# A change to a kernel

A Trainium2 kernel in raw Bass. Each change is traced through the code before it is run; then its result is given, and at the end why.

## The inputs

From the reference program:

~~~python
D_MODEL = 1024
BATCH = 1
SEQ = 256
DEPTH = 1
HEAD_DIM_A = 64
N_HEADS_A = 8
WIDTH_A = N_HEADS_A * HEAD_DIM_A
DILATED_BRANCHES = ((128, 1), (512, 4), (2048, 16))
N_HEADS_B = 8
QK_NOPE_DIM = 64
QK_ROPE_DIM = 32
V_HEAD_DIM = 64
QK_HEAD_DIM_B = QK_NOPE_DIM + QK_ROPE_DIM
Q_LORA_RANK = 768
KV_LORA_RANK = 256
WIDTH_B = N_HEADS_B * V_HEAD_DIM
ROPE_THETA = 10000.0
MIX_WIDTH = WIDTH_A + WIDTH_B
D_FF = 4 * D_MODEL
REL_BUCKETS = 32
REL_MAX_DIST = 2048
Q_BLOCK = 128
EPS = 1e-6
IN_SPLITS = (WIDTH_A, WIDTH_A, WIDTH_A, Q_LORA_RANK, KV_LORA_RANK, QK_ROPE_DIM)
IN_WIDTH = sum(IN_SPLITS)
DEPTH_2 = 2
PLE_DIM = 256
N_HEADS = 16
HEAD_DIM = 64
ATT_DIM = N_HEADS * HEAD_DIM
NSA_KV_HEADS = 4
NSA_KV_DIM = NSA_KV_HEADS * HEAD_DIM
CMP_BLOCK = 32
CMP_STRIDE = 16
CMP_HIDDEN = 256
SEL_BLOCK = 64
SEL_TOPN = 16
WINDOW = 512
NSA_Q_BLOCK = 64
NSA_PROJ = ATT_DIM + 6 * NSA_KV_DIM + 3 * N_HEADS
MOBA_KV_HEADS = 4
MOBA_KV_DIM = MOBA_KV_HEADS * HEAD_DIM
MOBA_BLOCK = 256
def setup_inputs(seed=0):
    out = dict(first_inputs(seed))
    for name, value in second_inputs(seed + 1).items():
        if name != "x":
            out[name + "_2"] = value
    return out
def setup_inputs(seed=0):
    import zlib
    import numpy as np
    out = dict(_drawn_inputs(seed))
    spreads = {}
    factors = {'qnorm_a_g': 4.199,
     'knorm_a_g': 4.011,
     'cq_norm_g': 5.852,
     'ckv_norm_g': 3.437,
     'qnorm_b_g': 3.586,
     'knorm_b_g': 3.232,
     'ln_ple_2': 5.016,
     'a_q_norm_2': 6.274,
     'a_k_norm_2': 4.851,
     'a_ck_pos_2': 7.173,
     'kv_norm_2': 3.31,
     'k_norm_shared_2': 5.31,
     'b_q_norm_2': 5.324,
     'moe_b_group_2': 6.15,
     'moe_b_expert_2': 3.996}
    for name, (base, spread) in spreads.items():
        noise = np.random.default_rng([zlib.crc32(name.encode()), seed]).standard_normal(out[name].shape)
        drawn = base * np.exp(spread * noise) if base else spread * noise
        out[name] = jnp.asarray(drawn.astype(out[name].dtype))
    for name, factor in factors.items():
        out[name] = (out[name] * factor).astype(out[name].dtype)
    return out
~~~

## The kernel

This version passes the check below. Parts that the changes do not touch are left out, as marked.

~~~python
import math
import numpy as np
TOKENS, TILES, P = 256, 2, 128
D_MODEL, KB = 1024, 8
HEADS_A, DIM_A = 8, 64
Q_RANK, KV_RANK, NOPE, ROPE = 768, 256, 64, 32
DIM_B = NOPE + ROPE
IN_WIDTH = 3 * HEADS_A * DIM_A + Q_RANK + KV_RANK + ROPE
NSA_WIDTH = 1024 + 6 * 256 + 48
HEADS, KV_HEADS, DIM = 16, 4, 64
N_CMP, CMP_PAD = 15, 16
EXPERTS, GROUPS, PER_GROUP = 32, 4, 8
SPAN = 384
MASKED = -1e30
EPS = 1e-6
SLOTS, SLOT, PAIRS = 8, 1024, 4
UNITS, RAW, UNIT = 32, 3, 3072
SORTED, SORT_TILES, EXTRA = 512, 4, 3
BLOCKS, DEPTH = EXPERTS + EXTRA, 5
# ... lines 20 to 26 left out
TABLE_WIDTH = _at
# ... lines 28 to 34 stand in the diff
def route_table():
    t = np.zeros((P, ROUTE_WIDTH), np.float32)
    def put(name, value, rows=P):
        at, width = ROUTE[name]
        t[:rows, at:at + width] = value
# ... lines 40 to 43 left out
    below = (e[:, None] < e[None]).astype(np.float32)
    put("first", np.concatenate([below, below], 1), EXPERTS)
# ... lines 46 to 51 stand in the diff
    put("tile", 1.0 * np.arange(SORT_TILES)[None])
# ... lines 53 to 60 left out
def constant_table():
    t = np.zeros((P, TABLE_WIDTH), np.float32)
    def put(name, value, rows=P):
        at, width = TABLE[name]
        t[:rows, at:at + width] = value.reshape(rows, width)
# ... lines 66 to 79 left out
    put("spread", np.tile(np.eye(CMP_PAD, dtype=np.float32), (1, 8)), CMP_PAD)
# ... lines 81 to 92 left out
def build_program(nc, a, out):
# ... lines 94 to 97 left out
    ALU, ACT, AX = mybir.AluOpType, mybir.ActivationFunctionType, mybir.AxisListType
    ds = bass.ds
    ctx = ExitStack()
    def sb(name, shape, dt=F32):
        return ctx.enter_context(nc.sbuf_tensor(name, shape, dt))
    def sem(name):
        return ctx.enter_context(nc.semaphore(name))
    bank = ctx.enter_context(nc.psum_tensor("bank", [P, 8, 512], F32))
    region = -(-nc.sbuf_base // 32) * 32
    ring = sb("ring", [P, SLOTS * SLOT + PAIRS * 2 * SLOT])
    mix_at = -(-nc.sbuf_base // 32) * 32
    mix = sb("mix", [P, TILES, D_MODEL])
    toep = sb("toep", [P, HEADS_A, SPAN])
# ... lines 111 to 127 left out
    weight_parts = nc.alloc_sbuf_tensor_at("weight_parts", [P, PAIRS, 2, SLOT], F32R,
                                           offset=region + SLOTS * SLOT * 4)
# ... lines 130 to 133 left out
    embed_turned = junk[:, 0:512].rearrange("p (k n) -> p k n", k=2)
# ... lines 135 to 139 left out
        at, width = TABLE[name]
# ... lines 141 to 144 left out
    kb = arena[:, 6784:8320].rearrange("p (t n) -> p t n", t=TILES)
# ... lines 146 to 159 stand in the diff
    sorted_low = nc.alloc_sbuf_tensor_at("sorted_low", [P, KB, SORTED], F32R, offset=rows_at)
    acc = arena[:, KB * SORTED:KB * SORTED + SORT_TILES * D_MODEL]
# ... lines 162 to 185 left out
    probT_at = -(-nc.sbuf_base // 32) * 32
    probT = sb("probT", [P, 2, SPAN])
    neg_max = sb("neg_max", [P, 4, 2])
    total = sb("total", [P, 2, 8])
    share = sb("share", [P, 8])
    part = sb("part", [P, 8, 64])
    rope = sb("rope", [P, 8, TILES, 16])
    posf = sb("posf", [P, TILES])
    place_turned = nc.alloc_sbuf_tensor_at("place_turned", [P, SORT_TILES, TOKENS], F32R, offset=probT_at + 2048)
    rope_tmp = rows[:, 1, 0:512].rearrange("p (x h d) -> p x h d", x=4, h=8)
    rope_k = sb("rope_k", [P, TILES, ROPE])
    bias_row = mix[0:HEADS_A, 0, 0:SPAN]
    spare = toep[:, :, :].rearrange("p h n -> p (h n)")
# ... lines 199 to 210 left out
    rt = sb("rt", [P, TILES, 256])
    cw = sb("cw", [P, TILES, EXPERTS])
    routes = sb("routes", [P, ROUTE_WIDTH])
    chosen = sb("chosen", [P, TILES, EXPERTS])
    picks = sb("picks", [P, 2, TILES, EXPERTS])
    slot_of = sb("slot_of", [P, 2, TILES])
    counts = sb("counts", [EXPERTS, P])
    bounds = sb("bounds", [P, 2, EXPERTS])
    home = sb("home", [P, EXPERTS])
# ... lines 220 to 225 stand in the diff
    toep_dram = nc.dram_tensor("toep_dram", [HEADS_A * P * SPAN], F32).ap()
    x_loaded, table_loaded, small_loaded, stored = (
        sem(n) for n in ("x_loaded", "table_loaded", "small_loaded", "stored"))
# ... lines 229 to 247 left out
        sem(n) for n in ("scores_made", "biased", "maxed", "probs_made", "probs_turned", "probT_ready", "values_made",
                         "mixed"))
    OPEN = 2
    c_scores, c_scored, c_shifted, c_exped, c_probs, c_turned, cT_ready, c_values, c_taken = (
        sem(n) for n in ("c_scores", "c_scored", "c_shifted", "c_exped", "c_probs", "c_turned", "cT_ready",
                         "c_values", "c_taken"))
# ... lines 254 to 256 left out
        sem(n) for n in ("doubled", "cmp_turned", "blocks_made", "cmp_hid_made", "gelu_done"))
    cmp_out_made, cmp_rows_ready, kc_turned, kcT_ready, gates_ready = (
        sem(n) for n in ("cmp_out_made", "cmp_rows_ready", "kc_turned", "kcT_ready", "gates_ready"))
    blocks_cleared, hid_turned, hid_kept = sem("blocks_cleared"), sem("hid_turned"), sem("hid_kept")
    acc_cleared = sem("acc_cleared")
    logits_made, shifted, exped, cw_ready = (sem(n) for n in ("logits_made", "shifted", "exped", "cw_ready"))
    chosen_made, counted, counts_ready, slots_made, place_made = (
        sem(n) for n in ("chosen_made", "counted", "counts_ready", "slots_made", "place_made"))
    gathered, sorted_ready, shares_made, steps_ready, masks_ready = (
        sem(n) for n in ("gathered", "sorted_ready", "shares_made", "steps_ready", "masks_ready"))
# ... lines 267 to 272 stand in the diff
        sem(n) for n in ("ex_up", "ex_silu", "ex_hid", "ex_turned", "ex_kept", "ex_down", "ex_added"))
    acc_rounded, acc_split = sem("acc_rounded"), sem("acc_split")
    hid_made, bent, hid_scaled, hid_high, hid_ready, down_made, units_added = (
        sem(n) for n in ("hid_made", "bent", "hid_scaled", "hid_high", "hid_ready", "down_made", "units_added"))
    embed_landed, embed_made, embed_taken = (sem(n) for n in ("embed_landed", "embed_made", "embed_taken"))
# ... lines 278 to 286 left out
        at = next_place[0]
# ... lines 288 to 309 left out
        layer = len(unit_at) - 1
# ... lines 311 to 328 left out
        wide = [512] * (n_cols // 512)
# ... lines 330 to 378 left out
        counts = {}
        for engine in ("act", "dve"):
# ... lines 381 to 454 left out
    l_nsa_o = linear(a["a_w_out_2"][0], KB, D_MODEL, x_parts, h, "add")
    n_moe, t_moe = [None, None], [None, None]
    n_ple, t_ple, t_embed, l_gate = ([None, None] for _ in range(4))
    def moe_and_ple(layer):
        n_moe[layer] = norm([(h, rows, D_MODEL)])
        t_embed[layer] = turn(embed[:, layer], 2, [(embed_turned, None)])
        t_moe[layer] = turn(h, KB, [(turned_x, gains[f"ln_ffn{layer}"])])
# ... lines 462 to 480 left out
    l_moba_o = linear(a["b_w_out_2"][0], KB, D_MODEL, x_parts, h, "add")
# ... lines 482 to 488 left out
    def core(heads_here, at, gate=None, add=False):
# ... lines 490 to 513 left out
        for half in range(2):
# ... lines 515 to 544 left out
    def dve_link(dve, ins):
        dve_steps[0] += 1
        ins.then_inc(dve_step, 1)
        dve.wait_ge(dve_step, dve_steps[0])
# ... lines 549 to 561 left out
        for i, (src, dest, _, r) in enumerate(n["parts"]):
# ... lines 563 to 633 left out
    def wait_turned(eng, jobs):
        for engine, s in (("act", act_turned), ("dve", dve_turned)):
            n = max((j["counts"].get(engine, 0) for j in jobs), default=0)
            if n:
                eng.wait_ge(s, n)
# ... lines 639 to 645 left out
                        pe.wait_ge(took_sem(before["engine"]), before["took"])
# ... lines 647 to 670 left out
    def split_first(eng, jobs, engine, lo=0, hi=PAIRS):
        first = jobs[0]["splits"][0]
        for number in range(first + lo, min(first + hi, jobs[0]["end"] + 1)):
            split(eng, number, engine)
    def take_linear(eng, jobs, engine):
        for group in zip(jobs[0::2], jobs[1::2]):
            for number in group[0]["splits"]:
                if number + PAIRS <= group[0]["end"]:
                    split(eng, number + PAIRS, engine)
            for j in group:
                if j["engine"] != engine:
                    continue
                eng.wait_ge(lin_made, j["made"])
                if j["rooted"]:
                    eng.wait_ge(rooted, j["rooted"])
                src = bank[:, j["m"] % 4, 0:j["width"]]
                if j["kind"] == "add":
                    nc.vector.tensor_tensor(j["dest"], j["dest"], src, ALU.add).then_inc(dve_took, 1)
                elif j["kind"] == "gate":
                    nc.scalar.activation(j["dest"], src, ACT.Sigmoid, scale=j["scale"]).then_inc(act_took, 1)
                elif j["rooted"] and engine == "act":
                    nc.scalar.activation(j["dest"], src, ACT.Copy, scale=j["scale"]).then_inc(act_took, 1)
                elif j["rooted"]:
                    nc.vector.tensor_scalar(j["dest"], src, j["scale"], None, ALU.mult).then_inc(dve_took, 1)
                elif engine == "act":
                    nc.scalar.copy(j["dest"], src).then_inc(act_took, 1)
                else:
                    nc.vector.tensor_copy(j["dest"], src).then_inc(dve_took, 1)
    def wait_took(eng, jobs):
        for engine in ("act", "dve"):
# ... lines 701 to 733 left out
        first, here = s["first"], s["heads"]
# ... lines 735 to 773 left out
        first, count = s["first"], len(s["heads"])
# ... lines 775 to 811 left out
        def link(ins):
            n_links[0] += 1
            ins.then_inc(mix_step, 1)
            dve.wait_ge(mix_step, n_links[0])
# ... lines 816 to 820 left out
                link(nc.vector.tensor_tensor(share4, share4, gates[:, :, c["at"]:c["at"] + 4, c["gate"]], ALU.mult))
# ... lines 822 to 829 left out
        first, here = s["first"], s["heads"]
# ... lines 831 to 924 left out
        for at in range(RAW):
# ... lines 926 to 943 left out
        slot = b % DEPTH
        return up_landed[slot], 32 * (layer * (BLOCKS // DEPTH) + b // DEPTH + 1)
    def low_at(layer, b):
        slot = b % DEPTH
# ... lines 948 to 951 left out
        first = BLOCKS * layer
# ... lines 953 to 1034 left out
    def dve_units(dve):
# ... lines 1036 to 1059 left out
        for t in range(TILES):
            for half in range(2):
                cols = h[:, t, half * 512:(half + 1) * 512]
                nc.vector.scalar_tensor_tensor(out=cols, in0=bank[:, 2 * t + half, :], scalar=scale[:, t:t + 1],
                                               in1=cols, op0=ALU.mult, op1=ALU.add).then_inc(units_added, 1)
    def wait_units_added(eng, s):
        eng.wait_ge(units_added, 4 * (s + 1))
    def pool_clear_acc(pool, layer):
        wait_took(pool, l_nsa_o if layer == 0 else l_moba_o)
        nc.gpsimd.memset(acc, 0.0).then_inc(acc_zeroed, 1)
    def by_chunk(x, t):
        return x[:, t, :].rearrange("p (c k) -> p k c", k=KB)
    high_rows = x_high[:, :, :].rearrange("p k n -> p (k n)").rearrange("p (t n) -> p t n", t=TILES)
    low_rows = x_low[:, :, :].rearrange("p k n -> p (k n)").rearrange("p (t n) -> p t n", t=TILES)
# ... lines 1074 to 1079 left out
    def dve_split_rows(dve, layer):
        r = n_moe[layer]["parts"][0][3]
        for t in range(TILES):
            dve.wait_ge(x_high_made, TILES * layer + t + 1)
            nc.vector.scalar_tensor_tensor(out=low_rows[:, t, :], in0=h[:, t, :], scalar=r["scale"][:, t:t + 1],
                                           in1=high_rows[:, t, :], op0=ALU.mult, op1=ALU.subtract).then_inc(x_split, 1)
    def table_of(name, n=P):
        at, width = ROUTE[name]
        return routes[0:n, at:at + width]
    def pe_route(pe, layer):
        for j in t_moe[layer]:
            wait_turned(pe, [j])
            for k in range(j["j"], j["j"] + 2):
                for t in range(TILES):
# ... lines 1094 to 1115 stand in the diff
            mm = nc.tensor.matmul(bank[0:EXPERTS, 1, 0:2], chosen[:, t, :], table_of("ones")[:, 0:2], start=t == 0,
                                  stop=t == 1)
        mm.then_inc(counted, 1)
        nc.tensor.matmul(bank[:, 2, 0:64], table_of("before"), chosen[:, :, :].rearrange("p t e -> p (t e)"), start=True,
                         stop=False, skip_group_check=True)
        nc.tensor.matmul(bank[:, 2, 32:64], table_of("ones"), chosen[:, 0, :], start=False, stop=False,
                         skip_group_check=True)
# ... lines 1123 to 1155 stand in the diff
                                         place[:, t, q * P:(q + 1) * P].bitcast(F32), ident)
        mm.then_inc(place_flipped, 1)
# ... lines 1158 to 1169 stand in the diff
        return w.rearrange("p (q k n) -> p q k n", q=2, k=KB)[:, :, 4 * j:4 * j + 4, :]
    def act_cast_expert(act, layer, b):
        act.wait_ge(*up_at(layer, b))
        if b >= 2:
            act.wait_ge(ex_up, BLOCKS * layer + b - 1)
        for j in range(2):
            nc.scalar.copy(half_of(expert_high[:, b % 2, :], j),
                           half_of(expert_w[:, b % DEPTH, 0:2048], j)).then_inc(ex_cast, 1)
    def dve_split_expert(dve, layer, b, halves=(0, 1)):
        for j in halves:
            dve.wait_ge(ex_cast, 2 * (BLOCKS * layer + b) + j + 1)
            nc.vector.tensor_tensor(half_of(expert_low[:, b % DEPTH, 0:2048], j),
# ... lines 1182 to 1190 stand in the diff
        tiles = []
        def copy_x(b):
            if b < EXPERTS and b % 8 == 0:
# ... lines 1194 to 1204 stand in the diff
                           bank[:, half, :]).then_inc(place_kept, 1)
# ... lines 1206 to 1211 stand in the diff
            if b:
# ... lines 1213 to 1217 left out
        for q in range(1, SORT_TILES):
            if q == 1:
                act.wait_ge(ex_added, first + BLOCKS)
            nc.scalar.copy(acc_high[:, q, :], acc[:, q * D_MODEL:(q + 1) * D_MODEL]).then_inc(acc_rounded, 1)
    def pe_experts(pe, layer):
        first = BLOCKS * layer
        def gate_up(b):
            pe.wait_ge(ex_copied, first + b + 1)
            pe.wait_ge(ex_copied_low, first + b + 1)
            if b >= 2:
                pe.wait_ge(ex_hid, first + b - 1)
            high, low = (w.rearrange("p (q k n) -> p k q n", q=2, k=KB)
                         for w in (expert_high[:, b % 2, :], expert_low[:, b % DEPTH, 0:2048]))
# ... lines 1231 to 1236 left out
                                          stop=k == KB - 1 and n == 2)
# ... lines 1238 to 1243 stand in the diff
        def low(b):
# ... lines 1245 to 1253 left out
        for b in range(BLOCKS + 2):
            if b < BLOCKS:
                gate_up(b)
# ... lines 1257 to 1263 stand in the diff
    def pe_combine(pe, layer):
        pe.wait_ge(ex_added, BLOCKS * (layer + 1))
# ... lines 1266 to 1269 left out
        for q in range(1, SORT_TILES):
            pe.wait_ge(acc_split, (SORT_TILES - 1) * layer + q)
# ... lines 1272 to 1278 left out
    def dve_experts(dve, layer):
        v = nc.vector
        first = BLOCKS * layer
        def hid(b):
            dve.wait_ge(ex_silu, first + b + 1)
            if b >= 2:
                dve.wait_ge(ex_turned, first + b - 1)
# ... lines 1286 to 1292 stand in the diff
            else:
                at = (b - EXPERTS + 1) * D_MODEL
# ... lines 1295 to 1298 left out
                dve.wait_ge(ex_added, first + b)
# ... lines 1300 to 1307 stand in the diff
            if b >= 3:
# ... lines 1309 to 1313 left out
        for q in range(1, SORT_TILES):
            dve.wait_ge(acc_rounded, (SORT_TILES - 1) * layer + q)
            v.tensor_tensor(acc_low[:, q, :], acc[:, q * D_MODEL:(q + 1) * D_MODEL], acc_high[:, q, :],
                            ALU.subtract).then_inc(acc_split, 1)
        dve.wait_ge(down_made, OPEN + UNITS + layer + 1)
        for t in range(TILES):
            for half in range(2):
# ... lines 1321 to 1367 stand in the diff
            dve_link(dve, ins)
        def c1(at):
            return rt[:, :, at]
        def wide(x, n):
            return x.unsqueeze(2).to_broadcast([P, TILES, n])
# ... lines 1373 to 1392 left out
        link(v.scalar_tensor_tensor(out=second_best, in0=picks[:, 0], scalar=2 * MASKED, in1=allowed, op0=ALU.mult,
                                    op1=ALU.add))
        link(v.tensor_reduce(c1(56), second_best, AX.X, ALU.max))
        first_best(second_best, c1(56), EXPERTS, table_of("rank"), picks[:, 1])
        v.tensor_tensor(chosen[:, :, :], picks[:, 0], picks[:, 1], ALU.add).then_inc(chosen_made, 1)
# ... lines 1398 to 1404 stand in the diff
                             bank[:, 2, 0:64].rearrange("p (t e) -> p t e", t=TILES).unsqueeze(1).to_broadcast(
                                 [P, 2, TILES, EXPERTS]), ALU.mult))
        link(v.tensor_reduce(slot_of[:, :, :], product, AX.X, ALU.add))
        for t in range(TILES):
            last = v.tensor_scalar(place[:, t, :], table_of("place"), slot_of[:, 0, t:t + 1], None, ALU.is_equal)
        link(last)
        for t in range(TILES):
            last = v.scalar_tensor_tensor(out=place[:, t, :], in0=table_of("place"), scalar=slot_of[:, 1, t:t + 1],
# ... lines 1413 to 1446 stand in the diff
        pe_experts(pe, layer)
# ... lines 1448 to 1452 left out
    def act_moe_and_ple(act, layer):
        take_turn(act, t_embed[layer], "act")
        take_turn(act, t_moe[layer], "act")
# ... lines 1456 to 1465 stand in the diff
        take_turn(act, t_ple[layer], "act")
# ... lines 1467 to 1471 left out
    def dve_moe_and_ple(dve, layer):
# ... lines 1473 to 1483 left out
        dve.wait_ge(embed_taken, 4 * (layer + 1))
        for g in range(2):
            take_linear(dve, l_gate[layer][2 * g:2 * g + 2], "dve")
            cols = slice(g * 512, (g + 1) * 512)
            for t in range(TILES):
                wait_took(dve, l_gate[layer][2 * g + t:2 * g + t + 1])
                nc.vector.tensor_tensor(ple_tmp[:, t, cols], ple_gate[:, t, cols], ple_y[:, t, cols],
                                        ALU.mult).then_inc(gated, 1)
                dve.wait_ge(gated, 4 * layer + 2 * g + t + 1)
                nc.vector.tensor_tensor(h[:, t, cols], h[:, t, cols], ple_tmp[:, t, cols], ALU.add).then_inc(ple_done, 1)
# ... lines 1494 to 1497 left out
        for wait in c["waits"]:
            sp.wait_ge(*wait)
        sp.dma_start(c["view"], c["src"]).then_inc(c["landed"][0], 16)
    def sp_embed(sp, layer):
        sp.wait_ge(mixed, (att_m["first"] if layer == 0 else n_heads[0]) // 4)
        sp.dma_start(embed_w, a["ple_w_proj_2"][layer].rearrange("(p k) n -> p k n", k=2)).then_inc(embed_landed, 16)
    @block.sync
    def _(sp):
# ... lines 1506 to 1525 left out
    def _(pool):
        steps = [0]
        def link(ins):
            steps[0] += 1
            ins.then_inc(pool_step, 1)
            pool.wait_ge(pool_step, steps[0])
        g = nc.gpsimd
        cleared_keys = [0]
        def clear_keys(keys):
            for x in range(2):
# ... lines 1536 to 1538 left out
# ... lines 1539 to 1544 stand in the diff
        pool.wait_ge(bias_row_ready, 1)
        pool.dma_start(toep_dram.rearrange("(h p n) -> h p n", h=HEADS_A, p=P),
                       bias_row[:, :].unsqueeze(1).to_broadcast([HEADS_A, P, SPAN])).then_inc(toep_spread, 16)
# ... lines 1548 to 1593 left out
# ... lines 1594 to 1605 stand in the diff
# ... lines 1606 to 1728 left out
    def _(act):
# ... lines 1730 to 1806 left out
        for i in range(2):
            act.wait_ge(hid_turned, i + 1)
            nc.scalar.copy(cmp_hid[:, i].rearrange("p c n -> p (c n)"), bank[:, 2 * i + 1, 0:128]).then_inc(hid_kept, 1)
# ... lines 1810 to 1814 left out
        split_first(act, l_nsa_o, "act", 0, 1)
# ... lines 1816 to 1821 stand in the diff
# ... lines 1822 to 1846 left out
        split_first(act, l_moba_o, "act", 0, 1)
# ... lines 1848 to 1853 stand in the diff
    @block.vector
    def _(dve):
        v = nc.vector
        def link(ins):
            dve_link(dve, ins)
# ... lines 1859 to 1893 left out
        link(v.scalar_tensor_tensor(out=rope[:, 3], in0=rope[:, 4], scalar=-1.0, in1=rope[:, 4], op0=ALU.mult,
                                    op1=ALU.max))
# ... lines 1896 to 1968 left out
        v.tensor_reduce(r_kc["sum"], cmp_sq[:, :, :], AX.X, ALU.add).then_inc(sums_ready, 1)
# ... lines 1970 to 1987 left out
# ... lines 1988 to 1994 stand in the diff
# ... lines 1995 to 2019 left out
# ... lines 2020 to 2026 stand in the diff
# ... lines 2027 to 2051 left out
~~~

## The check

Each version is built for the chip and then run in the instruction-level simulator with its race detector on. The run must end, and the outputs must be finite and agree with the reference within bounds. A version can fail by a data race, a semaphore race, a deadlock, NaN or inf, wrong values, a read of memory that it has not written, or a refusal by the build. The simulator fills memory that was never written with NaN and refuses most reads of bytes that still belong to an earlier tile. The race detector takes semaphore waits and drains, with what follows from them, as order. Queue order serves between TensorE's matmuls and transposes, except in the row-tile case below; on another engine it does not order a compute instruction's write after an earlier compute instruction's read, whatever the distance. It also counts as data races, when nothing orders them, two engines on one PSUM bank and 32-partition quadrant, reads included; two matmuls from different row tiles of one tiling mode into one bank and quadrant; and two Pool instructions in which different Q7 cores both read or both write the same 16 partitions, the cores being counted from each operand's start partition. A wait on an engine's compute instruction covers its earlier compute instructions. Most reads of SBUF or PSUM bytes last written under another tensor's name are refused, padding included.

## Change 1, to the kernel above

~~~diff
--- before.py
+++ after.py
@@ -28,7 +28,7 @@
 ROUTE = {}
 _at = 0
 for _name, _width in (("place", SORTED), ("before", 128), ("ones", 128), ("first", 64), ("bounds", 64), ("expert", 32),
-                      ("rank", 32), ("edge", EXTRA), ("extra", EXTRA), ("slot", SORT_TILES), ("tile", SORT_TILES)):
+                      ("rank", 32), ("pack", 32), ("below", EXTRA), ("next", SORT_TILES), ("edge", EXTRA), ("extra", EXTRA), ("slot", SORT_TILES), ("tile", SORT_TILES)):
     ROUTE[_name] = (_at, _width)
     _at += _width
 ROUTE_WIDTH = _at
@@ -46,6 +46,9 @@
     put("bounds", np.concatenate([below, e[:, None] <= e[None]], 1), EXPERTS)
     put("expert", e[None])
     put("rank", EXPERTS - e[None])
+    put("pack", 4.0 ** (e % 8)[None])
+    put("below", 128.0 * np.arange(1, EXTRA + 1)[None] - 1)
+    put("next", q + 1 + 128.0 * np.arange(SORT_TILES)[None])
     put("edge", 128.0 * np.arange(1, EXTRA + 1)[None])
     put("extra", 1.0 * np.arange(1, EXTRA + 1)[None])
     put("slot", q + 128.0 * np.arange(SORT_TILES)[None])
@@ -146,14 +149,14 @@
     kvb = second[:, :].rearrange("p (t n) -> p t n", t=TILES)
     moba_q = arena[:, 0:2048].rearrange("p (t n) -> p t n", t=TILES)
     moba_kv = arena[:, 2048:3072].rearrange("p (t n) -> p t n", t=TILES)
-    ple_y = toep[:, :, :].rearrange("p h n -> p (h n)")[:, 1024:3072].rearrange("p (t n) -> p t n", t=TILES)
+    ple_y = nc.alloc_sbuf_tensor_at("ple_y", [P, TILES, 5 * D_MODEL], F32, offset=mix_at - 4 * D_MODEL)[:, :, 0:D_MODEL]
     embed_w = arena[:, 0:2048].rearrange("p (k n) -> p k n", k=2)
     ple_gate = arena[:, 2048:4096].rearrange("p (t n) -> p t n", t=TILES)
     ple_tmp = arena[:, 4096:6144].rearrange("p (t n) -> p t n", t=TILES)
     expert_w = nc.alloc_sbuf_tensor_at("expert_w", [P, DEPTH, UNIT], F32, offset=region)
     place = nc.alloc_sbuf_tensor_at("place", [P, TILES, SORTED], F32R, offset=work_at)
     expert_low = nc.alloc_sbuf_tensor_at("expert_low", [P, DEPTH, UNIT], F32R, offset=region)
-    expert_high = nc.alloc_sbuf_tensor_at("expert_high", [P, 2, 2048], F32R, offset=region + DEPTH * UNIT * 4)
+    expert_high = nc.alloc_sbuf_tensor_at("expert_high", [P, 2, 2048], F32R, offset=mix_at)
     block_high = nc.alloc_sbuf_tensor_at("block_high", [P, 2, KB, P], F32R, offset=x_high_at)
     block_low = nc.alloc_sbuf_tensor_at("block_low", [P, 2, KB, P], F32R, offset=work_at + 4096)
     sorted_high = nc.alloc_sbuf_tensor_at("sorted_high", [P, KB, SORTED], F32R, offset=arena_at)
@@ -220,6 +223,11 @@
     steps_i = sb("steps_i", [P, EXPERTS + EXTRA], mybir.dt.int32)
     home_w = sb("home_w", [P, EXPERTS])
     extra_w = sb("extra_w", [P, EXTRA])
+    shares = sb("shares", [P, SORT_TILES, EXPERTS])
+    reached, packed, words = sb("reached", [P, SORT_TILES + 1, EXPERTS]), sb("packed", [P, EXPERTS]), sb("words", [P, 4])
+    beyond, extras = (sb(n, [P, EXTRA, EXPERTS])[:, :, :] for n in ("beyond", "extras"))
+    step_links = [0]
+    mask_a, mask_b = (probT[:, 0, 128 * i:128 * i + 128].rearrange("p (q e) -> p q e", q=SORT_TILES) for i in (1, 2))
     strays = sb("strays", [P, EXTRA])
     scratch = probT[:, :, :].rearrange("p a n -> p (a n)")
     silus, hids, hidTs = (junk[:, 256 * i:256 * i + 256].rearrange("p (b n) -> p b n", b=2) for i in range(3))
@@ -267,6 +275,8 @@
     place_flipped, place_kept, acc_zeroed = sem("place_flipped"), sem("place_kept"), sem("acc_zeroed")
     up_landed = [sem(f"up_landed{i}") for i in range(DEPTH)]
     low_landed = [sem(f"low_landed{i}") for i in range(DEPTH)]
+    step_link = sem("step_link")
+    bounds_kept, shares_kept = sem("bounds_kept"), sem("shares_kept")
     sorted_split, ex_cast, ex_split = sem("sorted_split"), sem("ex_cast"), sem("ex_split")
     ex_copied, ex_copied_low = sem("ex_copied"), sem("ex_copied_low")
     ex_up, ex_silu, ex_hid, ex_turned, ex_kept, ex_down, ex_added = (
@@ -1094,22 +1104,23 @@
                     mm = nc.tensor.matmul(bank[:, t, 0:36], turned_x[:, k, t * P:(t + 1) * P],
                                           route_w[:, layer, k, :], start=k == 0, stop=k == KB - 1)
         mm.then_inc(logits_made, 1)
-    def pe_embed(pe, layer):
-        wait_turned(pe, t_embed[layer])
-        pe.wait_ge(embed_landed, 16 * (layer + 1))
-        wait_turned(pe, t_moe[layer])
-        for t in range(TILES):
-            for half in range(2):
-                for k in range(2):
-                    mm = nc.tensor.matmul(bank[:, 4 + 2 * t + half, :], embed_turned[:, k, t * P:(t + 1) * P],
-                                          embed_w[:, k, half * 512:(half + 1) * 512], start=k == 0, stop=k == 1)
-                mm.then_inc(embed_made, 1)
-    def act_embed(act, layer):
-        for t in range(TILES):
-            for half in range(2):
-                act.wait_ge(embed_made, 4 * layer + 2 * t + half + 1)
-                nc.scalar.copy(ple_y[:, t, half * 512:(half + 1) * 512], bank[:, 4 + 2 * t + half, :]).then_inc(
-                    embed_taken, 1)
+    EMBED_BANKS = ((4, 5), (0, 3))
+    SORT_BANKS = (4, 5, 6, 7, 0, 1, 3, 2)
+    def pe_embed(pe, layer, t):
+        if t == 0:
+            wait_turned(pe, t_embed[layer])
+            pe.wait_ge(embed_landed, 16 * (layer + 1))
+            wait_turned(pe, t_moe[layer])
+        for half in range(2):
+            for k in range(2):
+                mm = nc.tensor.matmul(bank[:, EMBED_BANKS[t][half], :], embed_turned[:, k, t * P:(t + 1) * P],
+                                      embed_w[:, k, half * 512:(half + 1) * 512], start=k == 0, stop=k == 1)
+            mm.then_inc(embed_made, 1)
+    def act_embed(act, layer, t):
+        for half in range(2):
+            act.wait_ge(embed_made, 4 * layer + 2 * t + half + 1)
+            nc.scalar.copy(ple_y[:, t, half * 512:(half + 1) * 512], bank[:, EMBED_BANKS[t][half], :]).then_inc(
+                embed_taken, 1)
     def pe_places(pe, layer):
         pe.wait_ge(chosen_made, layer + 1)
         for t in range(TILES):
@@ -1123,33 +1134,36 @@
         pe.wait_ge(counts_ready, layer + 1)
         nc.tensor.matmul(bank[:, 2, 0:64], counts[:, :], table_of("first", EXPERTS), start=False, stop=True,
                          skip_group_check=True)
-        nc.tensor.matmul(bank[:, 2, 64:128], counts[:, :], table_of("bounds", EXPERTS), start=True, stop=True,
+        nc.tensor.matmul(bank[:, 1, 64:128], counts[:, :], table_of("bounds", EXPERTS), start=True, stop=True,
                          skip_group_check=True).then_inc(slots_made, 1)
     def pe_gather(pe, layer):
         pe.wait_ge(x_high_made, TILES * (layer + 1))
         pe.wait_ge(place_made, layer + 1)
         for half in range(2):
+            if half:
+                pe.wait_ge(embed_taken, 4 * (layer + 1))
+                pe.wait_ge(bounds_kept, layer + 1)
             for k in range(4 * half, 4 * half + 4):
-                if half:
-                    pe.wait_ge(sorted_split, KB * layer + k - 3)
                 for t in range(TILES):
-                    nc.tensor.matmul(bank[:, k % 4 + 4, :], by_chunk(high_rows, t)[:, k, :], place[:, t, :],
+                    nc.tensor.matmul(bank[:, SORT_BANKS[k], :], by_chunk(high_rows, t)[:, k, :], place[:, t, :],
                                      start=t == 0, stop=False)
             pe.wait_ge(x_split, TILES * (layer + 1))
             for k in range(4 * half, 4 * half + 4):
                 for t in range(TILES):
-                    mm = nc.tensor.matmul(bank[:, k % 4 + 4, :], by_chunk(low_rows, t)[:, k, :], place[:, t, :],
+                    mm = nc.tensor.matmul(bank[:, SORT_BANKS[k], :], by_chunk(low_rows, t)[:, k, :], place[:, t, :],
                                           start=False, stop=t == 1)
                 mm.then_inc(gathered, 1)
     def pe_shares(pe, layer):
         pe.wait_ge(cw_ready, layer + 1)
+        pe.wait_ge(sorted_split, KB * layer + 3)
         for q in range(SORT_TILES):
             for t in range(TILES):
-                mm = nc.tensor.matmul(bank[:, 3, q * EXPERTS:(q + 1) * EXPERTS],
+                mm = nc.tensor.matmul(bank[:, 6, q * EXPERTS:(q + 1) * EXPERTS],
                                       place[:, t, q * P:(q + 1) * P].bitcast(F32), cw[:, t, :], start=t == 0,
                                       stop=t == 1)
         mm.then_inc(shares_made, 1)
     def pe_flip_places(pe, layer):
+        pe.wait_ge(sorted_split, KB * layer + 6)
         for q in range(SORT_TILES):
             for t in range(TILES):
                 mm = nc.tensor.transpose(bank[:, q // 2, (q % 2) * 256 + t * P:(q % 2) * 256 + (t + 1) * P],
@@ -1158,12 +1172,12 @@
     def act_sort(act, layer):
         for k in range(KB):
             act.wait_ge(gathered, KB * layer + k + 1)
-            nc.scalar.activation(sorted_high[:, k, :], bank[:, 4 + k % 4, :], ACT.Copy,
+            nc.scalar.activation(sorted_high[:, k, :], bank[:, SORT_BANKS[k], :], ACT.Copy,
                                  scale=gains[f"ln_ffn{layer}"][:, k:k + 1]).then_inc(sorted_ready, 1)
     def dve_sort(dve, layer):
         for k in range(KB):
             dve.wait_ge(sorted_ready, KB * layer + k + 1)
-            nc.vector.scalar_tensor_tensor(out=sorted_low[:, k, :], in0=bank[:, 4 + k % 4, :],
+            nc.vector.scalar_tensor_tensor(out=sorted_low[:, k, :], in0=bank[:, SORT_BANKS[k], :],
                                            scalar=gains[f"ln_ffn{layer}"][:, k:k + 1], in1=sorted_high[:, k, :],
                                            op0=ALU.mult, op1=ALU.subtract).then_inc(sorted_split, 1)
     def half_of(w, j):
@@ -1182,9 +1196,8 @@
                                     half_of(expert_w[:, b % DEPTH, 0:2048], j),
                                     half_of(expert_high[:, b % 2, :], j), ALU.subtract).then_inc(ex_split, 1)
     def tiles_of(eng, b):
-        _, tiles = nc.values_load_multi_w_load_instructions(steps_i[0:1, b:b + 8], engines=[eng.engine], min_val=0,
-                                                            max_val=SORT_TILES - 1)
-        return tiles
+        packed = eng.value_load(steps_i[0:1, b // 8:b // 8 + 1], min_val=0, max_val=4 ** 8 - 1)
+        return [(packed >> 2 * j) & 3 for j in range(8)]
     def act_experts(act, layer):
         first = BLOCKS * layer
         act.wait_ge(steps_ready, layer + 1)
@@ -1194,11 +1207,13 @@
                 tiles.extend(tiles_of(act, b))
             at = tiles[b] * P if b < EXPERTS else (b - EXPERTS + 1) * P
             nc.scalar.copy(block_high[:, b % 2], sorted_high[:, :, ds(at, P)]).then_inc(ex_copied, 1)
-            nc.scalar.copy(block_low[:, b % 2], sorted_low[:, :, ds(at, P)]).then_inc(ex_copied_low, 1)
+            if b >= 2:
+                nc.scalar.copy(block_low[:, b % 2], sorted_low[:, :, ds(at, P)]).then_inc(ex_copied_low, 1)
         act.wait_ge(sorted_ready, KB * (layer + 1))
-        act.wait_ge(sorted_split, KB * (layer + 1))
         copy_x(0)
         copy_x(1)
+        act.wait_ge(shares_made, layer + 1)
+        nc.scalar.copy(shares[:, :, :].rearrange("p q e -> p (q e)"), bank[:, 6, 0:128]).then_inc(shares_kept, 1)
         act.wait_ge(place_flipped, layer + 1)
         for half in range(2):
             nc.scalar.copy(place_turned[:, 2 * half:2 * half + 2, :].rearrange("p q n -> p (q n)"),
@@ -1206,6 +1221,7 @@
         def keep(b):
             act.wait_ge(ex_turned, first + b + 1)
             nc.scalar.copy(hidTs[:, b % 2, :], bank[:, 6 + b % 2, 0:P]).then_inc(ex_kept, 1)
+        act.wait_ge(sorted_split, KB * (layer + 1))
         for b in range(BLOCKS):
             act.wait_ge(ex_up, first + b + 1)
             nc.scalar.activation(silus[:, b % 2, :], bank[:, 4 + b % 2, 0:P], ACT.Silu).then_inc(ex_silu, 1)
@@ -1238,6 +1254,8 @@
             mm.then_inc(ex_up, 1)
         def turn_hid(b):
             pe.wait_ge(ex_hid, first + b + 1)
+            if b == 0:
+                pe.wait_ge(shares_kept, layer + 1)
             if b >= 2:
                 pe.wait_ge(ex_kept, first + b - 1)
             nc.tensor.transpose(bank[:, 6 + b % 2, 0:P], hids[:, b % 2, :], ident).then_inc(ex_turned, 1)
@@ -1257,7 +1275,6 @@
             if 1 <= b <= BLOCKS:
                 turn_hid(b - 1)
             if b == 2:
-                pe.wait_ge(masks_ready, layer + 1)
                 pe.wait_ge(place_kept, 2 * (layer + 1))
             if b >= 2:
                 low(b - 2)
@@ -1286,7 +1303,7 @@
             v.tensor_tensor(hids[:, b % 2, :], silus[:, b % 2, :], bank[:, 4 + b % 2, P:2 * P], ALU.mult).then_inc(ex_hid, 1)
         def add(b):
             if b < EXPERTS:
-                if b % 8 == 0:
+                if b and b % 8 == 0:
                     tiles.extend(tiles_of(dve, b))
                 at = tiles[b] * D_MODEL
                 share_of = home_w[:, b:b + 1]
@@ -1300,8 +1317,12 @@
             v.scalar_tensor_tensor(out=here, in0=bank[:, 2 * (b % 2):2 * (b % 2) + 2, :].rearrange("p b n -> p (b n)"),
                                    scalar=share_of, in1=here, op0=ALU.mult, op1=ALU.add).then_inc(ex_added, 1)
         tiles = []
-        dve_split_expert(dve, layer, 1)
-        dve_masks(dve, layer)
+        dve.wait_ge(steps_ready, layer + 1)
+        tiles.extend(tiles_of(dve, 0))
+        dve.wait_ge(sorted_split, KB * (layer + 1))
+        for b in range(2):
+            v.tensor_copy(block_low[:, b % 2], sorted_low[:, :, ds(tiles[b] * P, P)]).then_inc(ex_copied_low, 1)
+        dve.wait_ge(masks_ready, layer + 1)
         dve.wait_ge(acc_zeroed, layer + 1)
         for b in range(BLOCKS):
             hid(b)
@@ -1321,47 +1342,62 @@
                 cols = h[:, t, half * 512:(half + 1) * 512]
                 v.tensor_tensor(cols, cols, bank[:, 2 * t + half, :], ALU.add).then_inc(units_added, 1)
     def act_route(act, layer):
+        act.wait_ge(shifted, layer + 1)
+        nc.scalar.activation(rt[:, :, 168:173], rt[:, :, 160:165], ACT.Exp).then_inc(exped, 1)
         act.wait_ge(counted, layer + 1)
         nc.scalar.copy(counts[:, :], bank[0:EXPERTS, 1, 0:1].to_broadcast([EXPERTS, P])).then_inc(counts_ready, 1)
-        act.wait_ge(shifted, layer + 1)
-        nc.scalar.activation(rt[:, :, 168:173], rt[:, :, 160:165], ACT.Exp).then_inc(exped, 1)
+        act.wait_ge(slots_made, layer + 1)
+        nc.scalar.copy(bounds[:, :, :].rearrange("p a e -> p (a e)"), bank[:, 1, 64:128]).then_inc(bounds_kept, 1)
         nc.scalar.preload_act_table(ACT.Silu)
-    def dve_masks(dve, layer):
-        v = nc.vector
+    def pool_steps(pool, layer):
+        g = nc.gpsimd
         def link(ins):
-            dve_link(dve, ins)
-        def c1(at):
-            return rt[:, :, at]
-        def wide(x, n):
-            return x.unsqueeze(2).to_broadcast([P, TILES, n])
+            ins.then_inc(step_link, 1)
+            step_links[0] += 1
+            pool.wait_ge(step_link, step_links[0])
         def over(x, n):
             return x.unsqueeze(1).to_broadcast([P, n, EXPERTS])
         def along(name, n):
             return table_of(name).unsqueeze(2).to_broadcast([P, n, EXPERTS])
         starts, ends = bounds[:, 0, :], bounds[:, 1, :]
-        dve.wait_ge(exped, layer + 1)
-        link(v.tensor_reduce(c1(37), rt[:, :, 168:172], AX.X, ALU.add))
-        link(v.scalar_tensor_tensor(out=c1(38), in0=c1(172), scalar=1.0, in1=c1(37), op0=ALU.add, op1=ALU.mult))
-        link(v.reciprocal(c1(57), c1(38)))
-        link(v.tensor_tensor(c1(58), c1(57), c1(172), ALU.mult))
-        by_first, by_second = rt[:, :, 176:208], rt[:, :, 208:240]
-        v.tensor_tensor(by_first, picks[:, 0], wide(c1(57), EXPERTS), ALU.mult)
-        link(v.tensor_tensor(by_second, picks[:, 1], wide(c1(58), EXPERTS), ALU.mult))
-        v.tensor_tensor(cw[:, :, :], by_first, by_second, ALU.add).then_inc(cw_ready, 1)
-        in0, in1 = (scratch[:, 256 + i * 128:384 + i * 128].rearrange("p (q e) -> p q e", q=SORT_TILES) for i in (0, 1))
-        v.tensor_tensor(in0, over(starts, SORT_TILES), along("slot", SORT_TILES), ALU.is_le)
-        link(v.tensor_tensor(in1, over(ends, SORT_TILES), along("slot", SORT_TILES), ALU.is_gt))
-        link(v.tensor_tensor(in0, in0, in1, ALU.mult))
-        dve.wait_ge(shares_made, layer + 1)
-        link(v.tensor_tensor(in0, in0, bank[:, 3, 0:128].rearrange("p (q e) -> p q e", q=SORT_TILES), ALU.mult))
-        link(v.tensor_tensor(in1, over(home[:, :], SORT_TILES), along("tile", SORT_TILES), ALU.is_equal))
-        link(v.tensor_tensor(in1, in1, in0, ALU.mult))
-        link(v.tensor_reduce(home_w[:, :], in1.rearrange("p q e -> p e q"), AX.X, ALU.add))
-        in1 = scratch[:, 0:96].rearrange("p (x e) -> p x e", x=EXTRA)
-        link(v.tensor_tensor(in1, over(home[:, :], EXTRA), along("extra", EXTRA), ALU.is_lt))
-        link(v.tensor_tensor(in1, in1, in0[:, 1:SORT_TILES, :], ALU.mult))
-        v.tensor_reduce(extra_w[:, :], in1, AX.X, ALU.add).then_inc(masks_ready, 1)
-        dve.wait_ge(masks_ready, layer + 1)
+        pool.wait_ge(bounds_kept, layer + 1)
+        def positive(x):
+            link(g.tensor_scalar(x, x, 0.0, 1.0, ALU.max, ALU.min))
+        def fold(x, total, n):
+            while n > 2:
+                n //= 2
+                link(g.tensor_tensor(x[:, :, 0:n], x[:, :, 0:n], x[:, :, n:2 * n], ALU.add))
+            return g.tensor_tensor(total, x[:, :, 0], x[:, :, 1], ALU.add)
+        passed = reached[:, 1:SORT_TILES]
+        g.tensor_tensor(passed, over(starts, EXTRA), along("below", EXTRA), ALU.subtract)
+        link(g.tensor_tensor(beyond, over(ends, EXTRA), along("edge", EXTRA), ALU.subtract))
+        positive(passed)
+        positive(beyond)
+        link(g.tensor_tensor(home[:, :], passed[:, 0], passed[:, 1], ALU.add))
+        link(g.tensor_tensor(home[:, :], home[:, :], passed[:, 2], ALU.add))
+        link(g.tensor_tensor(packed[:, :], home[:, :], table_of("pack"), ALU.mult))
+        link(fold(packed[:, :].rearrange("p (w j) -> p w j", w=4), words[:, 0:4], 8))
+        g.tensor_copy(steps_i[:, 0:4], words[:, 0:4])
+        link(g.tensor_tensor(extras, beyond, passed, ALU.mult))
+        link(g.tensor_tensor(extras, beyond, extras, ALU.subtract))
+        link(g.tensor_tensor(extras, extras, over(table_of("expert"), EXTRA), ALU.mult))
+        link(fold(extras, strays[:, :], EXPERTS))
+        g.tensor_copy(steps_i[:, EXPERTS:EXPERTS + EXTRA], strays[:, :]).then_inc(steps_ready, 1)
+        g.tensor_tensor(mask_a, along("next", SORT_TILES), over(starts, SORT_TILES), ALU.subtract)
+        link(g.tensor_tensor(mask_b, over(ends, SORT_TILES), along("slot", SORT_TILES), ALU.subtract))
+        positive(mask_a)
+        positive(mask_b)
+        link(g.tensor_tensor(mask_a, mask_a, mask_b, ALU.mult))
+        link(g.tensor_tensor(mask_b, reached[:, 0:SORT_TILES], reached[:, 1:SORT_TILES + 1], ALU.subtract))
+        pool.wait_ge(shares_kept, layer + 1)
+        link(g.tensor_tensor(mask_a, mask_a, shares[:, :, :], ALU.mult))
+        link(g.tensor_tensor(mask_b, mask_b, mask_a, ALU.mult))
+        link(g.tensor_tensor(extras, mask_a[:, 1:SORT_TILES], passed, ALU.mult))
+        link(g.tensor_tensor(extras, mask_a[:, 1:SORT_TILES], extras, ALU.subtract))
+        link(g.tensor_tensor(mask_b[:, 0:2], mask_b[:, 0:2], mask_b[:, 2:4], ALU.add))
+        g.tensor_tensor(home_w[:, :], mask_b[:, 0], mask_b[:, 1], ALU.add)
+        fold(extras, extra_w[:, :], EXPERTS).then_inc(masks_ready, 1)
+        pool.wait_ge(masks_ready, layer + 1)
     def dve_route(dve, layer):
         v = nc.vector
         def link(ins):
@@ -1398,7 +1434,15 @@
         link(v.tensor_tensor(rt[:, :, 160:164], groups, wide(c1(36), 4), ALU.subtract))
         v.tensor_tensor(c1(164), c1(56), c1(46), ALU.subtract).then_inc(shifted, 1)
         dve.wait_ge(chosen_made, layer + 1)
-        dve_split_expert(dve, layer, 0, (0,))
+        dve.wait_ge(exped, layer + 1)
+        link(v.tensor_reduce(c1(37), rt[:, :, 168:172], AX.X, ALU.add))
+        link(v.scalar_tensor_tensor(out=c1(38), in0=c1(172), scalar=1.0, in1=c1(37), op0=ALU.add, op1=ALU.mult))
+        link(v.reciprocal(c1(57), c1(38)))
+        link(v.tensor_tensor(c1(58), c1(57), c1(172), ALU.mult))
+        by_first, by_second = rt[:, :, 176:208], rt[:, :, 208:240]
+        v.tensor_tensor(by_first, picks[:, 0], wide(c1(57), EXPERTS), ALU.mult)
+        link(v.tensor_tensor(by_second, picks[:, 1], wide(c1(58), EXPERTS), ALU.mult))
+        v.tensor_tensor(cw[:, :, :], by_first, by_second, ALU.add).then_inc(cw_ready, 1)
         dve.wait_ge(slots_made, layer + 1)
         product = scratch[:, 0:128].rearrange("p (a t e) -> p a t e", a=2, t=TILES)
         link(v.tensor_tensor(product, picks[:, :, :, :],
@@ -1413,34 +1457,16 @@
                                           in1=place[:, t, :], op0=ALU.is_equal, op1=ALU.add)
         last.then_inc(place_made, 1)
         dve_split_rows(dve, layer)
-        link(v.tensor_copy(bounds[:, :, :].rearrange("p a e -> p (a e)"), bank[:, 2, 64:128]))
-        starts, ends = bounds[:, 0, :], bounds[:, 1, :]
-        link(v.tensor_scalar(home[:, :], starts, 128.0, None, ALU.is_ge))
-        for edge in (256.0, 384.0):
-            link(v.scalar_tensor_tensor(out=home[:, :], in0=starts, scalar=edge, in1=home[:, :], op0=ALU.is_ge,
-                                        op1=ALU.add))
-        link(v.tensor_copy(steps_i[:, 0:EXPERTS], home[:, :]))
-        def over(x, n):
-            return x.unsqueeze(1).to_broadcast([P, n, EXPERTS])
-        def along(name, n):
-            return table_of(name).unsqueeze(2).to_broadcast([P, n, EXPERTS])
-        in0, in1 = (scratch[:, i * 128:i * 128 + 96].rearrange("p (x e) -> p x e", x=EXTRA) for i in (0, 1))
-        v.tensor_tensor(in0, over(starts, EXTRA), along("edge", EXTRA), ALU.is_lt)
-        link(v.tensor_tensor(in1, over(ends, EXTRA), along("edge", EXTRA), ALU.is_gt))
-        link(v.tensor_tensor(in0, in0, in1, ALU.mult))
-        link(v.tensor_tensor(in0, in0, over(table_of("expert"), EXTRA), ALU.mult))
-        link(v.tensor_reduce(strays[:, :], in0, AX.X, ALU.add))
-        v.tensor_copy(steps_i[:, EXPERTS:EXPERTS + EXTRA], strays[:, :]).then_inc(steps_ready, 1)
-        dve_split_expert(dve, layer, 0, (1,))
         dve_sort(dve, layer)
     def pe_moe_and_ple(pe, layer):
         pe_turn(pe, t_embed[layer])
         wait_took(pe, l_nsa_o if layer == 0 else l_moba_o)
         pe_turn(pe, t_moe[layer])
         pe_route(pe, layer)
-        pe_embed(pe, layer)
+        pe_embed(pe, layer, 0)
         pe_places(pe, layer)
-        pe.wait_ge(embed_taken, 4 * (layer + 1))
+        pe_embed(pe, layer, 1)
+        pe.wait_ge(embed_taken, 4 * layer + 2)
         pe_gather(pe, layer)
         pe_shares(pe, layer)
         pe_flip_places(pe, layer)
@@ -1456,10 +1482,9 @@
         act_norm(act, n_moe[layer])
         nc.scalar.preload_act_table(ACT.Exp)
         act_split_rows(act, layer)
-        act_cast_expert(act, layer, 0)
-        act_embed(act, layer)
+        act_embed(act, layer, 0)
         act_route(act, layer)
-        act_cast_expert(act, layer, 1)
+        act_embed(act, layer, 1)
         act_sort(act, layer)
         act_experts(act, layer)
         split_first(act, l_gate[layer], "act", 0, 2)
@@ -1539,6 +1564,8 @@
                 pool.wait_ge(keys_cleared, cleared_keys[0])
         g.memset(zeros[:, :], 0.0)
         g.memset(kcT[:, :, :], 0.0)
+        g.memset(reached[:, 0:1, :], 1.0)
+        g.memset(reached[:, SORT_TILES:SORT_TILES + 1, :], 0.0)
         g.memset(eps[:, :], EPS).then_inc(cleared, 1)
         for dest, src in small:
             pool.dma_start(dest, src, allow_slow_non_contiguous=True).then_inc(small_loaded, 16)
@@ -1594,12 +1621,14 @@
         scale_heads(g, nks, scales(r_nk, 0, 4), pool_scaled)
         scale_heads(g, nkw, scales(r_nk, 4, 4), pool_scaled)
         pool_clear_acc(pool, 0)
+        pool_steps(pool, 0)
         pool.wait_ge(scale_ready, 6)
         scale_heads(g, mk, scales(r_mk, 0, 4), pool_scaled)
         pool.wait_ge(pool_scaled, 5)
         pool.wait_ge(lin_made, l_q[-1]["made"])
         clear_keys(mkT)
         pool_clear_acc(pool, 1)
+        pool_steps(pool, 1)
     @block.tensor
     def _(pe):
         pe.sem_inc(down_made, OPEN)
@@ -1816,6 +1845,8 @@
         take_turn(act, t_mix2, "act")
         split_first(act, l_nsa_o, "act", 1)
         take_linear(act, l_nsa_o, "act")
+        act_cast_expert(act, 0, 0)
+        act_cast_expert(act, 0, 1)
         nc.scalar.preload_act_table(ACT.Sqrt)
         wait_took(act, l_nsa_o)
         act_moe_and_ple(act, 0)
@@ -1848,6 +1879,8 @@
         take_turn(act, t_mix3, "act")
         split_first(act, l_moba_o, "act", 1)
         take_linear(act, l_moba_o, "act")
+        act_cast_expert(act, 1, 0)
+        act_cast_expert(act, 1, 1)
         nc.scalar.preload_act_table(ACT.Sqrt)
         wait_took(act, l_moba_o)
         act_moe_and_ple(act, 1)
@@ -1988,7 +2021,10 @@
         split_first(dve, l_nsa_o, "dve", 0, 1)
         take_turn(dve, t_mix2, "dve")
         split_first(dve, l_nsa_o, "dve", 1)
-        take_linear(dve, l_nsa_o, "dve")
+        take_linear(dve, l_nsa_o[0:2], "dve")
+        dve_split_expert(dve, 0, 0)
+        dve_split_expert(dve, 0, 1)
+        take_linear(dve, l_nsa_o[2:], "dve")
         wait_took(dve, l_nsa_o)
         dve_moe_and_ple(dve, 0)
         split_first(dve, l_kv, "dve", 0, 2)
@@ -2020,7 +2056,10 @@
         split_first(dve, l_moba_o, "dve", 0, 1)
         take_turn(dve, t_mix3, "dve")
         split_first(dve, l_moba_o, "dve", 1)
-        take_linear(dve, l_moba_o, "dve")
+        take_linear(dve, l_moba_o[0:2], "dve")
+        dve_split_expert(dve, 1, 0)
+        dve_split_expert(dve, 1, 1)
+        take_linear(dve, l_moba_o[2:], "dve")
         wait_took(dve, l_moba_o)
         dve_moe_and_ple(dve, 1)
     ctx.close()
~~~

### Trace

1. The diff in order.
- `ROUTE` gains `pack`, `below`, `next`, and `route_table` fills them.
- `ple_y` moves to its own tensor at `mix_at - 4096`, tile stride 20480 bytes. `expert_high` moves to `mix_at`.
- New SBUF: `shares`, `reached`, `packed`, `words`, `beyond`, `extras`; `mask_a`/`mask_b` in `probT`. New semaphores: `step_link`, `bounds_kept`, `shares_kept`.
- Embedding uses banks (4,5) then (0,3). Bounds go to bank 1 columns 64:128. Gather uses `SORT_BANKS`, shares bank 6, flips banks 0 and 1.
- `tiles_of` unpacks 2-bit fields. ACT copies the high blocks; DVE copies `block_low` for b = 0, 1.
- `dve_masks` becomes `pool_steps`; the `cw` chain moves into `dve_route`.
- Casts and splits of experts 0 and 1 move into the `l_nsa_o`/`l_moba_o` phases. Pool gets two memsets and two calls.

2. Bank 1. The counts matmul writes columns 0:2, ACT reads them and raises `counts_ready`, and PE waits on it before writing 64:128. ACT then waits `slots_made` and raises `bounds_kept`. Gather half 1 reaches bank 1 at k=5, behind `pe.wait_ge(bounds_kept, layer + 1)`.

3. Banks 0, 3, 2 in the gather. `pe_embed(…, 1)` writes banks 0 and 3 after `chosen_made`, so DVE has finished with the logits. Half 1 waits `embed_taken` ≥ 4(layer+1). Bank 2 is k=7; DVE's read of the slot sums precedes `place_made`, which PE waits for. Half 0 on banks 4..7 follows `embed_taken` ≥ 4·layer+2, covering 4 and 5.

4. Shares in bank 6 (k=2): `sorted_split` ≥ 8·layer+3 covers DVE's read, and that read follows ACT's by `sorted_ready`. Flips in banks 0, 1 (k=4, 5) wait for +6. Can `turn_hid(0)` hit bank 6 while ACT reads shares? `pe.wait_ge(shares_kept, layer + 1)` at b==0 forbids it. The down products in banks 0..3 follow `place_kept`, and `ex_copied_low` from DVE follows `sorted_split` 8.

5. Is there a cycle between Pool, ACT and DVE? ACT's `act_experts` waits `steps_ready`, which Pool raises before its wait on `shares_kept`. ACT then needs `shares_made`, which needs `cw_ready` from `dve_route` and three sorts by DVE. DVE waits for `steps_ready` only after `dve_sort`; `masks_ready` needs `shares_kept`, which ACT reaches independently. The order is acyclic.

6. Arithmetic of `pool_steps`. `starts - (128i - 1)` clamped to [0,1] is 1 exactly when starts ≥ 128i. `slot + 1 - starts` and `ends - slot` clamp to the membership tests. `reached[q] - reached[q+1]` with ends 1 and 0 is 1 only for home = q. Packed words are at most 4^8 - 1 = 65535, exact in fp32; index b//8 gives words 0..3 for b = 0, 8, 16, 24. `beyond - beyond*passed` gives the extras. The first two `fold` calls are linked. No Pool operand is in PSUM. `reached` edges are memset under the same name.

7. `mask_a`, `mask_b` occupy floats 128..383 of `probT`; `product` uses 0..127 and `place_turned` starts at float 512. They are disjoint.

8. Early cast. `expert_high` covers bytes `mix_at`..+16384: all of `mix` (8192) and toep floats 0..2047. PE's transposes read `mix`; the cast waits `up_at`. The SP waits behind that landing are left out, so this order cannot be closed from print alone. The expert 0 and 1 lows cover ring floats 0..2047 and 3072..5119, outside `weight_parts` (from 8192).

9. DVE's early split sits after `l_nsa_o[0:2]`. Its splits for the second column group were issued in that group's `number + PAIRS` loop, so PE is not starved by it.

10. New place of `ple_y`. `ring` has 8·1024 + 4·2·1024 = 16384 floats = 65536 bytes, and `mix_at` follows it at region + 65536. Tile 0 is therefore region + 61440 .. 65536, ring floats 15360..16383. Tile 1 is `mix_at` + 16384 .. 20480, the last 1024 floats of `toep`. `expert_w` ends at 5·3072 = 15360 and `expert_high` at `mix_at` + 16384. During the experts both tiles are untouched.

11. Who else holds floats 15360..16383? `weight_parts` starts at region + 32768 with shape [P, 4, 2, 1024]. Pair 3, part 1 starts at 8192 + 3·2048 + 1024 = 15360, exactly `ple_y[:, 0]`. The old `ple_y` was in toep floats 1024..3071, outside `weight_parts`.

12. Is `weight_parts` used while `ple_y` is live? `act_embed` writes `ple_y` before the experts. Its consumer is `ple_gate[:, t, cols], ple_y[:, t, cols]` in `dve_moe_and_ple`, after `take_linear(dve, l_gate[layer][2 * g:2 * g + 2], "dve")`. Between them comes `split_first(act, l_gate[layer], "act", 0, 2)`, and the gate linear runs on split weights. A 1024 × 1024 gate weight has 8192 floats per partition, eight SLOTs. `take_linear` renews `number + PAIRS`, the pattern of a four-pair ring, so one of the first four numbers lands in pair 3.

13. Could the tile 0 read come before pair 3 is rewritten? For g = 0, t = 0 the read waits for the finished gate product, which needs four 1024-float pieces for eight k blocks of 512 columns, hence all four pairs. The rewrite precedes the read on every schedule. `split`'s body is left out; its slot rule is inferred from `PAIRS` and the tensor's shape.

14. Is it a race first? The rewrite is needed for the lin_made that ACT waits on before it raises `act_took`, and DVE waits for `act_took`, so it is ordered before the read. Embedding writes are ordered well before. The bytes were last written as `weight_parts` and are read as `ple_y`, which the check refuses; without that refusal the values would be weight residues.

15. Banks, waits and Pool arithmetic hold. The fault expected first is the layer 0 read of `ple_y[:, 0, 0:512]` from bytes that the gate linear's pair 3 has taken over. It is met on every schedule. The forecast is a refused read of memory owned by another tensor; the remaining doubt is the unseen body of `split`.

Verdict before the run: it reads memory that it has not written, or goes out of bounds (chance of passing: 24 in 100).

### Result

The version failed with a semaphore race.

~~~text
SemaphoreRace: Activation (I-8139) increments semaphore 222:ex_copied_low from 2 to 3 and is not ordered after PE (I-3593)'s wait for it >= 2, which can be met by DVE (I-11180) (incremented it to 2) and also by this update: on hardware the wait may pass after either.
~~~

## Trying a fix

The change gives `ex_copied_low` two writers. In layer 0 DVE raises it to 1 and 2 with its copies for b = 0 and 1; ACT raises it to 3 in `copy_x(2)`. PE's named wait for >= 2 is that of `gate_up(1)`. ACT likely reaches `copy_x(2)` behind `ex_up` of expert 0, which implies only the count 1. Nothing puts ACT's update after DVE's second copy, so it could supply the second count while `block_low[:, 1]` is unfinished. The line under `if b >= 2:` sets this off. ACT's first low update needs an order after both DVE updates. A wait for `first + 2` before it supplies that in both layers; ACT's later updates inherit it. No new semaphore in the diff has two raising engines.

~~~diff
--- before.py
+++ after.py
@@ -1209,4 +1209,6 @@
             nc.scalar.copy(block_high[:, b % 2], sorted_high[:, :, ds(at, P)]).then_inc(ex_copied, 1)
             if b >= 2:
+                if b == 2:
+                    act.wait_ge(ex_copied_low, first + 2)
                 nc.scalar.copy(block_low[:, b % 2], sorted_low[:, :, ds(at, P)]).then_inc(ex_copied_low, 1)
         act.wait_ge(sorted_ready, KB * (layer + 1))
~~~

ACT's update to 3 now follows the two increments that PE's wait counts, and the same holds at 37 and 38 in layer 1. DVE issues both copies before it waits for `masks_ready`, and they need nothing from `copy_x(2)`, so no cycle arises. The larger risk is a fault hidden so far: `ple_y[:, 0]` shares its bytes with pair 3 of `weight_parts`, as steps 11 to 14 argue, and the gate linear may overwrite it. Chance of passing: 50 in 100.

The patched version failed with a data race.

~~~text
RaceCondition: Single-core race (core 0)
READ(ple_y_55) without proper synchronization with prior op WRITE(weight_parts_49) which is DVE instruction #894, but this READ is only synchronized with DVE instructions through #890.
Prior Instruction I-11987 : DVE TensorTensor wait:S[weights_high]>=80 out=[dt.float32r@weight_parts_49_set+7168:[[8192, 128], [1, 1024]]] in=[dt.float32@ring_set+7168:[[16384, 128], [1, 1024]], dt.float32r@weight_parts_49_set+6144:[[8192, 128], [1, 1024]]] op=AluOpType.subtract  update:S[weights_split]++1
Current Instruction I-11989 : DVE TensorTensor wait:S[act_took]>=17 out=[dt.float32@arena_set+4096:[[8320, 128], [1, 512]]] in=[dt.float32@arena_set+2048:[[8320, 128], [1, 512]], dt.float32@ple_y_55_set:[[10240, 128], [1, 512]]] op=AluOpType.mult  update:S[gated]++1
~~~

### A second try, on top of the first

The first fault is gone; another that it hid now shows, the one argued in steps 10 to 14. DVE #894 writes 1024 floats at `weight_parts`+7168: pair 3, part 1, byte 32768 + 28672 = 61440 past `region`. `ple_y[:, 0]` starts at 65536 - 4096, the same byte, and the gate product reads it later. The `ple_y` line of the change sets this off. Tile 0 needs bytes free of weight parts during the gate linear, yet `expert_high` fills its old place, toep floats 1024..2047, during the experts. So the gap serves until `down_made` shows the experts and combine finished; then DVE, which writes the colliding part, copies tile 0 back and waits for the copy. The reader takes that copy. Tile 1, the last toep floats, meets neither tensor.

~~~diff
--- before.py
+++ after.py
@@ -151,4 +151,5 @@
     moba_kv = arena[:, 2048:3072].rearrange("p (t n) -> p t n", t=TILES)
     ple_y = nc.alloc_sbuf_tensor_at("ple_y", [P, TILES, 5 * D_MODEL], F32, offset=mix_at - 4 * D_MODEL)[:, :, 0:D_MODEL]
+    ple_first = toep[:, :, :].rearrange("p h n -> p (h n)")[:, 1024:2048]
     embed_w = arena[:, 0:2048].rearrange("p (k n) -> p k n", k=2)
     ple_gate = arena[:, 2048:4096].rearrange("p (t n) -> p t n", t=TILES)
@@ -1340,4 +1341,5 @@
                             ALU.subtract).then_inc(acc_split, 1)
         dve.wait_ge(down_made, OPEN + UNITS + layer + 1)
+        dve_link(dve, v.tensor_copy(ple_first, ple_y[:, 0, :]))
         for t in range(TILES):
             for half in range(2):
@@ -1515,5 +1517,6 @@
             for t in range(TILES):
                 wait_took(dve, l_gate[layer][2 * g + t:2 * g + t + 1])
-                nc.vector.tensor_tensor(ple_tmp[:, t, cols], ple_gate[:, t, cols], ple_y[:, t, cols],
+                nc.vector.tensor_tensor(ple_tmp[:, t, cols], ple_gate[:, t, cols],
+                                        ple_y[:, t, cols] if t else ple_first[:, cols],
                                         ALU.mult).then_inc(gated, 1)
                 dve.wait_ge(gated, 4 * layer + 2 * g + t + 1)
~~~

The copy reads tile 0 before DVE splits the gate weights, and `dve_link` orders both that later overwrite and the later read of `ple_first`. `down_made` follows the last use of `expert_high`, and the embedding write precedes the gather through `embed_taken`. The kernel before the change kept `ple_y` in these toep floats, so they should be free through the gate. The risks are an unprinted use of the gap or toep after the experts, and another hidden fault in layer 1. Chance of passing: 77 in 100.

The patched version passed the check.

The last run confirms both patches together. On a chip the patched version was not run. The patch cures both faults: ACT's block 2 low copy waits behind DVE's second copy, and tile 0 leaves the gap before it is overwritten. It lets ACT's block 2 low copy no longer overlap DVE's second, and adds one DVE copy per layer. That the gap stays free until that copy, and the toep floats from the copy to the gate product, is a guess at left-out lines, which the pass supports.

## Why change 1 failed

A count names no engine, so an increment that a wait does not count but that could satisfy it early must be ordered after the wait or after those it counts. ACT's first low update had neither order. In the passing kernel ACT alone raised `ex_copied_low`, once per block.

The second fault is one of storage: a tensor placed by offset needs its bytes from first write to last read, and an overwrite needs order against that read even on one engine. The old `ple_y` lay in toep, outside `weight_parts`. The reported write comes two instructions before the read and takes its raw weights from the last ring slot, so it is likely the renewal of pair 3 for the second column group, which the first gate product does not need.

A chip can be harmed (not run): the engines are unsynchronised except by semaphores, as the Trainium skill's architecture page states, so PE could read `block_low[:, 1]` before DVE fills it. Ordering the write before the read would still leave weights where the embedding should be.

The trace in hindsight. Step 4 is incomplete. What it says, "`ex_copied_low` from DVE follows `sorted_split` 8", holds for DVE's two increments, but it leaves out ACT as the second producer. Step 1 likewise does not mention ACT's branch `if b >= 2`. No step set the values of each incrementer against `first + b + 1`. Step 5 tested Pool, ACT and DVE for a cycle only, which cannot reveal the gap.

Step 15 is false where it says that the waits hold, and its ranking fails: block 1 of the experts comes before the gate product in layer 0.

Steps 10 and 11 found the overlap, and the second run showed it. Step 14 misjudged its form. It took the rewrite that the first product needs, which is ordered, and passed over the renewal by `number + PAIRS`, which step 12 had named. DVE likely issues that one for the second group just before the read. The read's only wait is for `act_took`, which does not cover that write, so the detector reported a data race, not a refused read.

To carry over. When a change hands some increments of a counting semaphore to a second engine, list every incrementer with its values and check that each later increment is ordered after the waits it could satisfy early, or after the increments those waits count; otherwise add that order with a wait, as the patch does, or give each engine its own semaphore.
